# A change to a kernel

A Trainium2 kernel in raw Bass. Each change is traced through the code before it is run; then its result is given, and at the end why.

## The inputs

From the reference program:

~~~python
D_MODEL = 1024
BATCH = 1
SEQ = 256
DEPTH = 2
N_A_LAYERS = DEPTH // 2
N_B_LAYERS = DEPTH - N_A_LAYERS
N_HEADS = 8
HEAD_DIM = D_MODEL // N_HEADS
N_KV_HEADS = 2
HEAD_GROUP = N_HEADS // N_KV_HEADS
KV_DIM = N_KV_HEADS * HEAD_DIM
IDX_HEADS = 4
IDX_DIM = 64
IDX_TOPK_MAX = 256
DSA_Q_BLOCK = 128
MOBA_BLOCK = 256
MOBA_TOPK = 3
MOBA_Q_CHUNK = 16
N_GROUPS = 4
EXPERTS_PER_GROUP = 8
N_EXPERTS = N_GROUPS * EXPERTS_PER_GROUP
TOP_EXPERTS = 2
D_EXPERT = 512
MOE_ROW_BLOCK = 128
PLE_DIM = 256
ALPHA = (2.0 * DEPTH) ** 0.25
BETA = (8.0 * DEPTH) ** -0.25
LN_EPS = 1e-5
A_SPLITS = (D_MODEL, D_MODEL + KV_DIM, D_MODEL + 2 * KV_DIM,
            D_MODEL + 2 * KV_DIM + IDX_HEADS * IDX_DIM,
            D_MODEL + 2 * KV_DIM + IDX_HEADS * IDX_DIM + IDX_DIM)
A_COLS = A_SPLITS[-1] + IDX_HEADS
kernel_name = 'yoco_dsa_moba_hmoe_trunk'
_drawn_inputs = setup_inputs
def setup_inputs(seed: int = 0) -> dict:
    key = jax.random.key(seed)
    ks = jax.random.split(key, 18)
    f32 = jnp.float32
    def nrm(k, shape, scale):
        return jax.random.normal(k, shape, f32) * scale
    a_col_scale = jnp.concatenate([
        jnp.ones((D_MODEL + KV_DIM,), f32),
        jnp.full((KV_DIM,), BETA, f32),
        jnp.ones((A_COLS - D_MODEL - 2 * KV_DIM,), f32)])
    kv_col_scale = jnp.concatenate([jnp.ones((KV_DIM,), f32), jnp.full((KV_DIM,), BETA, f32)])
    return {
        'x': nrm(ks[0], (BATCH, SEQ, D_MODEL), 1.0),
        'p': nrm(ks[1], (DEPTH, BATCH, SEQ, PLE_DIM), 1.0),
        'w_in_a': nrm(ks[2], (N_A_LAYERS, D_MODEL, A_COLS), D_MODEL ** -0.5) * a_col_scale,
        'w_o_a': nrm(ks[3], (N_A_LAYERS, D_MODEL, D_MODEL), BETA * D_MODEL ** -0.5),
        'w_kv_shared': nrm(ks[4], (D_MODEL, 2 * KV_DIM), D_MODEL ** -0.5) * kv_col_scale,
        'w_q_b': nrm(ks[5], (N_B_LAYERS, D_MODEL, D_MODEL), D_MODEL ** -0.5),
        'w_o_b': nrm(ks[6], (N_B_LAYERS, D_MODEL, D_MODEL), BETA * D_MODEL ** -0.5),
        'w_router_group': nrm(ks[7], (DEPTH, D_MODEL, N_GROUPS), D_MODEL ** -0.5),
        'b_router_group': nrm(ks[8], (DEPTH, N_GROUPS), 0.01),
        'w_router_expert': nrm(ks[9], (DEPTH, D_MODEL, N_EXPERTS), D_MODEL ** -0.5),
        'b_router_expert': nrm(ks[10], (DEPTH, N_EXPERTS), 0.01),
        'w_gate': nrm(ks[11], (DEPTH, N_EXPERTS, D_MODEL, D_EXPERT), D_MODEL ** -0.5),
        'w_up': nrm(ks[12], (DEPTH, N_EXPERTS, D_MODEL, D_EXPERT), D_MODEL ** -0.5),
        'w_down': nrm(ks[13], (DEPTH, N_EXPERTS, D_EXPERT, D_MODEL), BETA * D_EXPERT ** -0.5),
        'w_ple': nrm(ks[14], (DEPTH, PLE_DIM, D_MODEL), BETA * PLE_DIM ** -0.5),
        'w_ple_gate': nrm(ks[15], (DEPTH, D_MODEL, D_MODEL), D_MODEL ** -0.5),
        'ln_g': 1.0 + nrm(ks[16], (DEPTH, 3, D_MODEL), 0.02),
        'ln_b': nrm(ks[17], (DEPTH, 3, D_MODEL), 0.02),
    }
def setup_inputs(seed=0):
    import zlib
    import numpy as np
    out = dict(_drawn_inputs(seed))
    spreads = {}
    factors = {'b_router_group': 7.02, 'b_router_expert': 6.751}
    for name, (base, spread) in spreads.items():
        noise = np.random.default_rng([zlib.crc32(name.encode()), seed]).standard_normal(out[name].shape)
        drawn = base * np.exp(spread * noise) if base else spread * noise
        out[name] = jnp.asarray(drawn.astype(out[name].dtype))
    for name, factor in factors.items():
        out[name] = (out[name] * factor).astype(out[name].dtype)
    return out
~~~

## The kernel

This version passes the check below. Parts that the changes do not touch are left out, as marked.

~~~python
from contextlib import ExitStack
import concourse.bass as bass
from concourse import mybir
ALU = mybir.AluOpType
ACT = mybir.ActivationFunctionType
F32 = mybir.dt.float32
I32 = mybir.dt.int32
AX_X = mybir.AxisListType.X
P = 128
T = 256
TB = T // P
D = 1024
KC = D // P
DEPTH = 2
HEADS, KV_HEADS, HD = 8, 2, 128
GROUP = HEADS // KV_HEADS
KV = KV_HEADS * HD
IDX_HEADS, IDX_DIM = 4, 64
TOPK = min(256, T // 4)
NG, EPG = 4, 8
NE = NG * EPG
F = 512
PLE = 256
PC = PLE // P
ALPHA = (2.0 * DEPTH) ** 0.25
EPS = 1e-5
SCALE = HD ** -0.5
NEG = -1e30
TAKEN = -3e38
AW = P + T
BLK = (slice(0, P), slice(P, AW))
# ... lines 32 to 44 left out
IQ0 = D + 2 * KV
IK0 = IQ0 + IDX_HEADS * IDX_DIM
# ... lines 47 to 53 stand in the diff
            return ctx.enter_context(nc.sbuf_tensor(name, shape, dt))
        def sem(name):
            return ctx.enter_context(nc.semaphore(name))
        bank = [ctx.enter_context(nc.psum_tensor(f"bank{i}", [P, 512], F32)) for i in range(8)]
        ring = sb("ring", [P, SLOTS, SLOT])
        h = sb("h", [P, TB, D])
        acc = sb("acc", [P, TB, D])
        hT = sb("hT", [P, KC, T])
        lnp = sb("lnp", [P, 2, D])
        lnrow = sb("lnrow", [1, D])
        scratch = sb("scratch", [P, SCRATCH])
# ... lines 65 to 71 stand in the diff
        dist = sb("dist", [P, AW])
        causal = sb("causal", [P, AW])
        iota = sb("iota", [P, CAP])
# ... lines 75 to 81 stand in the diff
        em = sb("em", [P, TB, NE])
        etmp = sb("etmp", [P, TB, NE])
# ... lines 84 to 89 left out
        at = [0]
        def view(n):
            at[0] += n
            assert at[0] <= SCRATCH
            return scratch[:, at[0] - n:at[0]]
        qT = view(HEADS * T).rearrange("p (h t) -> p h t", h=HEADS)
        kT = view(KV_HEADS * T).rearrange("p (h t) -> p h t", h=KV_HEADS)
        v = view(TB * KV).rearrange("p (b c) -> p b c", b=TB)
        iqT = view(2 * T).rearrange("p (h t) -> p h t", h=2)
        ikT = view(T)
        iw = view(TB * IDX_HEADS).rearrange("p (b h) -> p b h", b=TB)
# ... lines 101 to 110 stand in the diff
        pick = view(TB * P).rearrange("p (b e s) -> p b e s", b=TB, e=LANES)
        wpick = view(TB * P).rearrange("p (b e s) -> p b e s", b=TB, e=LANES)
# ... lines 113 to 118 left out
        at[0] = 0
        gate = view(4 * 512).rearrange("p (n c) -> p n c", n=4)
        gated = view(4 * 512).rearrange("p (n c) -> p n c", n=4)
        at[0] = 0
        psb = view(DEPTH * TB * PLE).rearrange("p (l b c) -> p l b c", l=DEPTH, b=TB)
        x_in, small_in, p_in = sem("x_in"), sem("small_in"), sem("p_in")
# ... lines 125 to 137 stand in the diff
        ple_dot, gate_dot, gate_sig = sem("ple_dot"), sem("gate_dot"), sem("gate_sig")
        mix_dot, out_sent = sem("mix_dot"), sem("out_sent")
        class Attention:
# ... lines 141 to 146 stand in the diff
                self.relued = sem(f"relued_{layer}")
                self.qk = sem(f"qk_{layer}")
                self.logits = sem(f"logits_{layer}")
                self.peak = sem(f"peak_{layer}")
                self.exps = sem(f"exps_{layer}")
                self.normed = sem(f"normed_{layer}")
                self.p_turn = sem(f"p_turn_{layer}")
                self.probT_ready = sem(f"probT_ready_{layer}")
                self.pv = sem(f"pv_{layer}")
                self.o_copied = sem(f"o_copied_{layer}")
# ... lines 157 to 173 left out
        attn = [Attention(layer) for layer in range(DEPTH)]
# ... lines 175 to 186 left out
        A_IDX = 0
        W_KV, W_Q, W_O, W_PLE = (1, 9), (2, 10), (4, 12), (6, 14)
        BEFORE = (6, 14, len(dense))
        TURN = BEFORE[0] % SLOTS
        assert all(n % SLOTS == TURN for n in BEFORE[:DEPTH]) and len(dense) - BEFORE[1] <= SLOTS
        def dense_slot(j):
            return ring[:, j % SLOTS, 0:dense[j][1] * dense[j][2]].rearrange("p (k n) -> p k n", n=dense[j][2])
        def dense_here(eng, j):
            eng.wait_ge(dense_landed[j % SLOTS], 16 * (j // SLOTS + 1))
# ... lines 196 to 208 left out
        def passes(eng, layer, group, new_round=None):
# ... lines 210 to 227 left out
        def _(sp):
            def load_dense(j):
                sp.dma_start(dense_slot(j), dense[j][0]).then_inc(dense_landed[j % SLOTS], 16)
            def load_expert(S, layer, first_group, c):
# ... lines 232 to 237 left out
                else:
                    r0 = (j - 2 * GATE_CHUNKS) * P
# ... lines 240 to 246 stand in the diff
                for c in range(SLOTS):
                    j = BEFORE[layer] + c - SLOTS
                    if j >= 0:
                        sp.wait_ge(dense_used, j + 1)
                    load_expert(S, layer, 0, c)
                with sp.Fori(0, NGRP // 2 - 1) as i:
                    for c in range(SLOTS, SLOTS + PAIR):
                        sp.wait_ge(S.used, i * PAIR + (c - SLOTS + 1))
# ... lines 255 to 260 left out
                with sp.If(top > CAP):
                    sp.wait_ge(S.used, NGRP * GCH)
                    sp.sem_inc(M.used, SLOTS)
                    with sp.Fori(0, ROUNDS - 1) as r:
                        with sp.Fori(0, NGRP // 2) as i:
                            for c in range(PAIR):
                                sp.wait_ge(M.used, r * (NGRP * GCH) + i * PAIR + (c + 1))
                                load_expert(M, layer, i * 2, c)
                    sp.wait_ge(M.used, SLOTS + (ROUNDS - 1) * NGRP * GCH)
# ... lines 270 to 276 stand in the diff
                           allow_small_or_imprecise_dtypes=True).then_inc(consts_ready, 1)
            nc.gpsimd.iota(dist[:, BLK[1]], [[1, T]], base=-P, channel_multiplier=-1,
# ... lines 279 to 283 left out
            nc.gpsimd.memset(ones[:, :], 1.0).then_inc(consts_ready, 1)
            for n in range(3 * DEPTH):
                for k, par in enumerate((ln_g, ln_b)):
                    rows = 2 * n + k
                    if rows:
                        pool.wait_ge(lnp_ready, rows)
# ... lines 290 to 312 stand in the diff
                    nc.scalar.copy(iqT, bank[4][:, :].rearrange("p (h t) -> p h t", h=2)).then_inc(A.idx_copied, 1)
                    nc.scalar.copy(ikT, bank[5][:, 0:T]).then_inc(A.idx_copied, 1)
# ... lines 315 to 358 stand in the diff
                act.wait_ge(r_exp_in, 2 * layer + 2)
                nc.scalar.activation(small[:, 40:42], small[:, 40:42], ACT.Exp).then_inc(r_exp, 1)
            def expert_group(S, n, g, turn, q, round_=None):
# ... lines 362 to 366 left out
                nc.scalar.activation(sig, bank[2][:, :], ACT.Sigmoid).then_inc(S.sigmoid, 1)
                act.wait_ge(S.mturn, n + 1)
                nc.scalar.copy(midT, bank[6][:, :].rearrange("p (c s) -> p c s", c=DOWN_CHUNKS)).then_inc(S.midT, 1)
# ... lines 370 to 401 stand in the diff
            V = nc.vector
            def link(ins):
# ... lines 404 to 433 stand in the diff
                    for n in range(IDX_HEADS):
                        if b == 0:
                            dve.wait_ge(A.relued, n + 1)
# ... lines 437 to 444 left out
                link(V.tensor_tensor(pen, pen, causal[:, :], ALU.add))
            def attention(layer, A):
# ... lines 447 to 493 stand in the diff
                    each = [P, TB, width]
                    link(V.tensor_tensor(tmp, values, wide(peak.unsqueeze(2), each), ALU.is_equal))
# ... lines 496 to 499 left out
                V.tensor_tensor(gtmp[:, :, :], g, wide(small[:, 34:36].unsqueeze(2), [P, TB, NG]),
                                ALU.subtract).then_inc(r_exp_in, 1)
# ... lines 502 to 530 left out
            def expert_group(S, n, g, turn, q, round_=None):
# ... lines 532 to 547 left out
                for k in range(4):
                    dve.wait_ge(S.comb, n * 4 + (k + 1))
                    a = acc[:, k // 2, (k % 2) * 512:(k % 2 + 1) * 512]
                    V.tensor_tensor(a, a, bank[k][:, :], ALU.add).then_inc(S.added, 1)
            def next_round(done):
                V.tensor_scalar(rank[:, :, :], rank[:, :, :], -float(CAP), None, ALU.add).then_inc(done, 1)
            dve.wait_ge(consts_ready, 5)
            link(V.tensor_scalar(ident[:, :], dist[:, BLK[0]], 0.0, None, ALU.is_equal))
# ... lines 556 to 610 stand in the diff
                    ins = mm(o, hT[:, k, b * P:(b + 1) * P], w[:, k, c0:c0 + n], start=(k == 0), stop=(k == KC - 1))
                return ins
            def index_scores(A):
                dense_here(pe, A_IDX)
# ... lines 615 to 695 stand in the diff
                mm(bank[5][:, NE:2 * NE], ones[:, :], assign[:, 0, :], start=True, stop=False)
                mm(bank[5][:, NE:2 * NE], tri[:, :], assign[:, 1, :], start=False, stop=True)
                for b in range(TB):
                    ins = mm(bank[5][:, 2 * NE:3 * NE], ones[:, :], assign[:, b, :], start=(b == 0), stop=(b == 1))
                ins.then_inc(ranked, 1)
            def expert_group(S, n, g, turn, q, round_=None):
# ... lines 702 to 745 left out
                for k in range(4):
                    b, half_ = k // 2, k % 2
# ... lines 748 to 795 stand in the diff
        arrays[f"in_{name}"] = a
        args.append(nc.dram_tensor(f"in_{name}", a.shape, mybir.dt.from_np(a.dtype), kind="ExternalInput").ap())
# ... lines 798 to 801 left out
~~~

## The check

Each version is built for the chip and then run in the instruction-level simulator with its race detector on. The run must end, and the outputs must be finite and agree with the reference within bounds. A version can fail by a data race, a semaphore race, a deadlock, NaN or inf, wrong values, a read of memory that it has not written, or a refusal by the build. The simulator fills memory that was never written with NaN and refuses most reads of bytes that still belong to an earlier tile.

## Change 1, to the kernel above

~~~diff
--- before.py
+++ after.py
@@ -47,7 +47,7 @@
 IW0 = IK0 + IDX_DIM
 A_COLS = IW0 + IDX_HEADS
 IDXW = A_COLS - IQ0
-def trunk(nc, x, p, w_in_a, w_o_a, w_kv, w_q_b, w_o_b, w_rg, b_rg, w_re, b_re,
+def trunk(nc, x, p, w_in_a, w_o_a, w_kv, w_q_b, w_o_b, w_router, b_router,
           w_gate, w_up, w_down, w_ple, w_pg, ln_g, ln_b, out):
     with ExitStack() as ctx:
         def sb(name, shape, dt=F32):
@@ -65,7 +65,6 @@
         pT = sb("pT", [P, DEPTH, PC, T])
         wr = sb("wr", [P, DEPTH, KC, NG + NE])
         brow = sb("brow", [1, DEPTH, NG + NE])
-        br = sb("br", [P, DEPTH, NG + NE])
         ident = sb("ident", [P, P])
         tri = sb("tri", [P, P])
         ones = sb("ones", [P, P])
@@ -75,7 +74,7 @@
         rev = sb("rev", [P, NE])
         small = sb("small", [P, 64])
         stats = sb("stats", [P, TB, 2, 6])
-        mv = sb("mv", [P, TB, 5])
+        mv = sb("mv", [P, TB, 4])
         lg = sb("lg", [P, TB, NG + NE])
         gsel = sb("gsel", [P, TB, NG])
         gtmp = sb("gtmp", [P, TB, NG])
@@ -101,10 +100,10 @@
         score = view(AW)
         pen = view(AW)
         bias = view(2 * AW).rearrange("p (n c) -> p n c", n=2)
-        prob = view(3 * AW).rearrange("p (n c) -> p n c", n=3)
-        probT = view(2 * AW).rearrange("p (n c) -> p n c", n=2)
+        prob = view(2 * AW).rearrange("p (n c) -> p n c", n=2)
+        probT = view(AW)
         top8 = view(8)
-        at[0] -= 7 * AW + 8
+        at[0] -= 5 * AW + 8
         relu = view(4 * AW).rearrange("p (n c) -> p n c", n=4)
         at[0] = 0
         xgT = view(KC * P).rearrange("p (k s) -> p k s", k=KC)
@@ -125,13 +124,11 @@
         row_in, lnp_ready = sem("row_in"), sem("lnp_ready")
         vs = sem("vector_step")
         consts_ready = sem("consts_ready")
-        bias_dot = sem("bias_dot")
         dense_landed = [sem(f"dense_landed{i}") for i in range(SLOTS)]
         dense_used = sem("dense_used")
         h_ready, turned = sem("h_ready"), sem("turned")
-        hT_a, hT_v = sem("hT_by_scalar"), sem("hT_by_vector")
+        hT_ready = sem("hT_ready")
         p_turned, pT_ready = sem("p_turned"), sem("pT_ready")
-        ln_stats, ln_scaled = sem("ln_stats"), sem("ln_scaled")
         routed, router_dot, ranked = sem("routed"), sem("router_dot"), sem("ranked")
         r_exp_in, r_exp = sem("router_exp_in"), sem("router_exp")
         max_ready = sem("max_ready")
@@ -141,6 +138,7 @@
             def __init__(self, layer):
                 self.idx_copied = sem(f"idx_copied_{layer}")
                 self.k_dot = sem(f"k_dot_{layer}")
+                self.q_dot = sem(f"q_dot_{layer}")
                 self.kv_copied = sem(f"kv_copied_{layer}")
                 self.q_copied = sem(f"q_copied_{layer}")
                 self.rel_dot = sem(f"rel_dot_{layer}")
@@ -240,7 +238,15 @@
                     src = w_down[layer, bass.ds(e0, LANES), r0:r0 + P, :].rearrange("e p n -> p e n")
                 dst = ring[:, (TURN + c) % SLOTS, :].rearrange("p (e n) -> p e n", e=LANES)
                 sp.dma_start(dst, src).then_inc(S.landed[(TURN + c) % SLOTS], 16)
-            for j in range(BEFORE[0]):
+            for b in range(TB):
+                sp.dma_start(h[:, b, :], x[0, b * P:(b + 1) * P, :]).then_inc(x_in, 16)
+            load_dense(A_IDX)
+            load_dense(W_KV[0])
+            sp.dma_start(wr[:, :, :, :], w_router).then_inc(small_in, 16)
+            sp.dma_start(brow[0:1, :, :], b_router).then_inc(small_in, 16)
+            for layer in range(DEPTH):
+                sp.dma_start(psb[:, layer, :, :], p[layer, 0, :, :].rearrange("(b p) c -> p b c", p=P)).then_inc(p_in, 16)
+            for j in range(W_Q[0], BEFORE[0]):
                 load_dense(j)
             for layer in range(DEPTH):
                 S, M = main[layer], more[layer]
@@ -270,7 +276,7 @@
                 for j in range(BEFORE[layer], BEFORE[layer + 1]):
                     sp.wait_ge(S.used, NGRP * GCH - SLOTS + j - BEFORE[layer] + 1)
                     load_dense(j)
-            sp.wait_ge(out_sent, 16 * TB)
+            sp.wait_ge(out_sent, 16 * 2 * TB)
         @block.gpsimd
         def _(pool):
             nc.gpsimd.iota(dist[:, BLK[0]], [[1, P]], base=0, channel_multiplier=-1,
@@ -290,23 +296,16 @@
                     pool.dma_start(lnrow[0:1, :], par[n // 3, n % 3:n % 3 + 1, :]).then_inc(row_in, 16)
                     pool.wait_ge(row_in, 16 * (rows + 1))
                     if n and k == 0:
-                        pool.wait_ge(h_ready, TB * n)
+                        pool.wait_ge(h_ready, 4 * n)
                     nc.gpsimd.partition_broadcast(lnp[:, k, :], lnrow[0:1, :]).then_inc(lnp_ready, 1)
         @block.scalar
         def _(act):
-            for b in range(TB):
-                act.dma_start(h[:, b, :], x[0, b * P:(b + 1) * P, :]).then_inc(x_in, 16)
-            for layer in range(DEPTH):
-                act.dma_start(psb[:, layer, :, :], p[layer, 0, :, :].rearrange("(b p) c -> p b c", p=P)).then_inc(p_in, 16)
-                act.dma_start(wr[:, layer, :, 0:NG], w_rg[layer].rearrange("(k p) n -> p k n", p=P)).then_inc(small_in, 16)
-                act.dma_start(wr[:, layer, :, NG:], w_re[layer].rearrange("(k p) n -> p k n", p=P)).then_inc(small_in, 16)
-            act.dma_start(brow[0:1, :, 0:NG], b_rg.rearrange("(a l) n -> a l n", a=1)).then_inc(small_in, 16)
-            act.dma_start(brow[0:1, :, NG:], b_re.rearrange("(a l) n -> a l n", a=1)).then_inc(small_in, 16)
             def copy_hT(event, first_bank):
-                for b in range(TB):
-                    act.wait_ge(turned, 4 * event + 2 * b + 1)
-                    nc.scalar.copy(hT[:, 0:4, b * P:(b + 1) * P],
-                                   bank[first_bank + 2 * b][:, :].rearrange("p (k t) -> p k t", k=4)).then_inc(hT_a, 1)
+                for m in range(4):
+                    b, j = divmod(m, 2)
+                    act.wait_ge(turned, 4 * event + m + 1)
+                    nc.scalar.copy(hT[:, 4 * j:4 * j + 4, b * P:(b + 1) * P],
+                                   bank[first_bank + m][:, :].rearrange("p (k t) -> p k t", k=4)).then_inc(hT_ready, 1)
             def attention(layer, A):
                 if layer == 0:
                     act.wait_ge(dense_used, A_IDX + 1)
@@ -315,44 +314,45 @@
                     nc.scalar.mul(iw, bank[5][:, T:T + TB * IDX_HEADS].rearrange("p (b h) -> p b h", b=TB),
                                   IDX_HEADS ** -0.5).then_inc(A.idx_copied, 1)
                     for n in range(IDX_HEADS):
-                        act.wait_ge(A.rel_dot, n + 1)
-                        nc.scalar.activation(relu[:, n, :], bank[4 + n][:, 0:AW], ACT.Relu,
+                        act.wait_ge(A.rel_dot, n // 2 + 1)
+                        nc.scalar.activation(relu[:, n, :], bank[n][:, 0:AW], ACT.Relu,
                                              scale=IDX_DIM ** -0.5).then_inc(A.relued, 1)
-                kb = 4 if layer == 0 else 6
                 act.wait_ge(A.k_dot, 1)
-                nc.scalar.copy(kT, bank[kb][:, :].rearrange("p (h t) -> p h t", h=2)).then_inc(A.kv_copied, 1)
+                nc.scalar.copy(kT, bank[6][:, :].rearrange("p (h t) -> p h t", h=2)).then_inc(A.kv_copied, 1)
                 act.wait_ge(dense_used, W_KV[layer] + 1)
-                nc.scalar.copy(v, bank[kb + 1][:, :].rearrange("p (b c) -> p b c", b=TB)).then_inc(A.kv_copied, 1)
-                for n in range(HEADS // 2):
-                    act.wait_ge(dense_used, W_Q[layer] + n // 2 + 1)
-                    nc.scalar.copy(qT[:, 2 * n:2 * n + 2, :],
-                                   bank[n][:, :].rearrange("p (h t) -> p h t", h=2)).then_inc(A.q_copied, 1)
+                nc.scalar.copy(v, bank[7][:, :].rearrange("p (b c) -> p b c", b=TB)).then_inc(A.kv_copied, 1)
+                if layer == 0:
+                    for n in range(DEPTH):
+                        act.wait_ge(p_turned, n + 1)
+                        nc.scalar.copy(pT[:, n, :, :], bank[4 + n][:, :].rearrange("p (k t) -> p k t", k=PC)).then_inc(pT_ready, 1)
+                def copy_q(n):
+                    if n % 4 < 3:
+                        act.wait_ge(A.q_dot, n // 4 * 3 + n % 4 + 1)
+                    else:
+                        act.wait_ge(dense_used, W_Q[layer] + n // 4 + 1)
+                    nc.scalar.copy(qT[:, n, :], bank[n % 4][:, 0:T]).then_inc(A.q_copied, 1)
                 def exps(n):
                     act.wait_ge(A.peak, 2 * n + 2)
                     for b in range(TB):
-                        nc.scalar.activation(prob[:, n % 3, BLK[b]], prob[:, n % 3, BLK[b]], ACT.Exp,
+                        nc.scalar.activation(prob[:, n % 2, BLK[b]], prob[:, n % 2, BLK[b]], ACT.Exp,
                                              bias=small[:, 2 * n + b:2 * n + b + 1],
                                              accum_out=small[:, 16 + 2 * n + b:17 + 2 * n + b]).then_inc(A.exps, 1)
-                def copies(n):
+                def copy_out(n):
+                    act.wait_ge(A.pv, n + 1)
+                    nc.scalar.copy(qT[:, n, :], bank[7][:, 0:T]).then_inc(A.o_copied, 1)
+                for n in range(4):
+                    copy_q(n)
+                exps(0)
+                for n in range(HEADS):
+                    if n:
+                        copy_out(n - 1)
+                    if n + 1 < HEADS:
+                        exps(n + 1)
+                    if n < 4:
+                        copy_q(4 + n)
                     act.wait_ge(A.p_turn, n + 1)
-                    if n >= 2:
-                        act.wait_ge(A.pv, n - 1)
-                    nc.scalar.copy(probT[:, n % 2, :], bank[4 + n % 2][:, 0:AW]).then_inc(A.probT_ready, 1)
-                def outs(n):
-                    act.wait_ge(A.pv, n + 1)
-                    nc.scalar.copy(hT[:, n, :], bank[6 + n % 2][:, 0:T]).then_inc(A.o_copied, 1)
-                for n in range(HEADS + 2):
-                    if n < HEADS:
-                        exps(n)
-                    if 1 <= n <= HEADS:
-                        copies(n - 1)
-                    if n >= 2:
-                        outs(n - 2)
-            def layer_norm(n):
-                for b in range(TB):
-                    act.wait_ge(ln_stats, TB * n + b + 1)
-                    nc.scalar.activation(h[:, b, :], acc[:, b, :], ACT.Identity, bias=mv[:, b, 3:4],
-                                         scale=mv[:, b, 2:3]).then_inc(ln_scaled, 1)
+                    nc.scalar.copy(probT, bank[6][:, 0:AW]).then_inc(A.probT_ready, 1)
+                copy_out(HEADS - 1)
             def router(layer):
                 act.wait_ge(r_exp_in, 2 * layer + 1)
                 nc.scalar.activation(gtmp[:, :, :], gtmp[:, :, :], ACT.Exp).then_inc(r_exp, 1)
@@ -370,32 +370,26 @@
                 down_done(act, S, n)
                 for k in range(2):
                     nc.scalar.copy(y[:, k * 512:(k + 1) * 512], bank[4 + k][:, :]).then_inc(S.y, 1)
-            act.wait_ge(p_turned, DEPTH)
-            for layer in range(DEPTH):
-                nc.scalar.copy(pT[:, layer, :, :], bank[6 + layer][:, :].rearrange("p (k t) -> p k t", k=PC)).then_inc(pT_ready, 1)
             copy_hT(0, 0)
             for layer in range(DEPTH):
                 attention(layer, attn[layer])
-                layer_norm(3 * layer)
                 copy_hT(1 + 3 * layer, 0)
                 router(layer)
                 passes(act, layer, expert_group)
-                layer_norm(3 * layer + 1)
                 copy_hT(2 + 3 * layer, 4)
-                for k in range(2):
-                    for b in range(TB):
-                        if b == 0:
-                            act.wait_ge(gate_dot, 2 * layer + k + 1)
-                        else:
-                            act.wait_ge(dense_used, W_PLE[layer] + k + 2)
-                        n = 2 * k + b
-                        nc.scalar.activation(gate[:, n, :], bank[4 + n][:, :], ACT.Sigmoid).then_inc(gate_sig, 1)
-                layer_norm(3 * layer + 2)
+                for m in range(4):
+                    if m < 2:
+                        act.wait_ge(gate_dot, 2 * layer + m + 1)
+                    else:
+                        act.wait_ge(dense_used, W_PLE[layer] + m)
+                    nc.scalar.activation(gate[:, m, :], bank[4 + m][:, :], ACT.Sigmoid).then_inc(gate_sig, 1)
                 if layer + 1 < DEPTH:
                     copy_hT(3 + 3 * layer, 0)
-            for b in range(TB):
-                act.wait_ge(h_ready, TB * 3 * DEPTH - TB + b + 1)
-                act.dma_start(out[0, b * P:(b + 1) * P, :], h[:, b, :]).then_inc(out_sent, 16)
+            for m in range(4):
+                b, j = divmod(m, 2)
+                act.wait_ge(h_ready, 4 * (3 * DEPTH - 1) + m + 1)
+                act.dma_start(out[0, b * P:(b + 1) * P, j * 512:(j + 1) * 512],
+                              h[:, b, j * 512:(j + 1) * 512]).then_inc(out_sent, 16)
         @block.vector
         def _(dve):
             steps = [0]
@@ -404,30 +398,23 @@
                 steps[0] += 1
                 ins.then_inc(vs, 1)
                 dve.wait_ge(vs, steps[0])
-            def copy_hT(event, first_bank):
-                for b in range(TB):
-                    dve.wait_ge(turned, 4 * event + 2 * b + 2)
-                    V.tensor_copy(hT[:, 4:8, b * P:(b + 1) * P],
-                                  bank[first_bank + 2 * b + 1][:, :].rearrange("p (k t) -> p k t", k=4)).then_inc(hT_v, 1)
-            def sum_block(b):
-                for k in range(2):
-                    link(V.bn_stats(stats[:, b, k, :], acc[:, b, k * 512:(k + 1) * 512]))
+            def stats_of(b, j):
+                link(V.bn_stats(stats[:, b, j, :], acc[:, b, j * 512:(j + 1) * 512]))
+            def layer_norm(n, b):
+                mean, var, dev, step = (mv[:, b, i:i + 1] for i in range(4))
                 link(V.bn_aggr(mv[:, b, 0:2], stats[:, b, :, :]))
-                var, dev, tmp = mv[:, b, 1:2], mv[:, b, 2:3], mv[:, b, 4:5]
                 link(V.tensor_scalar(var, var, EPS, None, ALU.add))
-                link(V.tensor_scalar(tmp.bitcast(I32), var.bitcast(I32), 1, None, ALU.logical_shift_right))
-                link(V.tensor_scalar(dev.bitcast(I32), tmp.bitcast(I32), -1.0, float(0x5F3759DF), ALU.mult, ALU.add))
+                link(V.tensor_scalar(step.bitcast(I32), var.bitcast(I32), 1, None, ALU.logical_shift_right))
+                link(V.tensor_scalar(dev.bitcast(I32), step.bitcast(I32), -1.0, float(0x5F3759DF), ALU.mult, ALU.add))
                 for _ in range(3):
-                    link(V.scalar_tensor_tensor(tmp, dev, var, dev, ALU.mult, ALU.mult))
-                    link(V.tensor_scalar(tmp, tmp, -0.5, 1.5, ALU.mult, ALU.add))
-                    link(V.tensor_tensor(dev, dev, tmp, ALU.mult))
-                V.scalar_tensor_tensor(mv[:, b, 3:4], mv[:, b, 0:1], -1.0, mv[:, b, 2:3], ALU.mult, ALU.mult).then_inc(ln_stats, 1)
-            def layer_norm(n):
+                    link(V.scalar_tensor_tensor(step, dev, var, dev, ALU.mult, ALU.mult))
+                    link(V.tensor_scalar(step, step, -0.5, 1.5, ALU.mult, ALU.add))
+                    link(V.tensor_tensor(dev, dev, step, ALU.mult))
                 dve.wait_ge(lnp_ready, 2 * n + 2)
-                for b in range(TB):
-                    dve.wait_ge(ln_scaled, TB * n + b + 1)
-                    link(V.tensor_tensor(h[:, b, :], h[:, b, :], lnp[:, 0, :], ALU.mult))
-                    V.tensor_tensor(h[:, b, :], h[:, b, :], lnp[:, 1, :], ALU.add).then_inc(h_ready, 1)
+                for j in range(2):
+                    c = slice(j * 512, (j + 1) * 512)
+                    link(V.scalar_tensor_tensor(h[:, b, c], acc[:, b, c], mean, lnp[:, 0, c], ALU.subtract, ALU.mult))
+                    V.scalar_tensor_tensor(h[:, b, c], h[:, b, c], dev, lnp[:, 1, c], ALU.mult, ALU.add).then_inc(h_ready, 1)
             def pick_keys(A):
                 dve.wait_ge(A.idx_copied, 3)
                 for b in range(TB):
@@ -447,47 +434,43 @@
                 if layer == 0:
                     pick_keys(A)
                 mask = pen if layer == 0 else causal[:, :]
-                def logits(n):
+                def softmax(n):
                     link(V.scalar_tensor_tensor(bias[:, n % 2, :], dist[:, :], 2.0 ** -(8 * (n + 1) / HEADS), mask,
                                                 ALU.mult, ALU.add))
                     dve.wait_ge(A.qk, n + 1)
-                    if n >= 3:
-                        dve.wait_ge(A.p_turn, n - 2)
-                    V.scalar_tensor_tensor(prob[:, n % 3, :], bank[n % 4][:, 0:AW], SCALE, bias[:, n % 2, :],
+                    if n >= 2:
+                        dve.wait_ge(A.p_turn, n - 1)
+                    V.scalar_tensor_tensor(prob[:, n % 2, :], bank[4 + n % 2][:, 0:AW], SCALE, bias[:, n % 2, :],
                                            ALU.mult, ALU.add).then_inc(A.logits, 1)
                     dve.wait_ge(A.logits, n + 1)
                     for b in range(TB):
-                        V.tensor_reduce(small[:, 2 * n + b:2 * n + b + 1], prob[:, n % 3, BLK[b]], AX_X, ALU.max,
+                        V.tensor_reduce(small[:, 2 * n + b:2 * n + b + 1], prob[:, n % 2, BLK[b]], AX_X, ALU.max,
                                         negate=True).then_inc(A.peak, 1)
-                def norms(n):
                     dve.wait_ge(A.exps, 2 * n + 2)
                     link(V.reciprocal(small[:, 32:34], small[:, 16 + 2 * n:18 + 2 * n]))
                     for b in range(TB):
-                        V.tensor_scalar(prob[:, n % 3, BLK[b]], prob[:, n % 3, BLK[b]], small[:, 32 + b:33 + b], None,
+                        V.tensor_scalar(prob[:, n % 2, BLK[b]], prob[:, n % 2, BLK[b]], small[:, 32 + b:33 + b], None,
                                         ALU.mult).then_inc(A.normed, 1)
                     dve.wait_ge(A.normed, 2 * n + 2)
-                for n in range(HEADS + 1):
-                    if n < HEADS:
-                        logits(n)
-                    if n:
-                        norms(n - 1)
-                for k in range(2):
-                    for b in range(TB):
+                for n in range(HEADS):
+                    softmax(n)
+                for b in range(TB):
+                    for j in range(2):
                         if b == 0:
-                            dve.wait_ge(mix_dot, 2 * layer + k + 1)
+                            dve.wait_ge(mix_dot, 2 * layer + j + 1)
                         else:
-                            dve.wait_ge(dense_used, W_O[layer] + k + 1)
-                        link(V.scalar_tensor_tensor(acc[:, b, k * 512:(k + 1) * 512], h[:, b, k * 512:(k + 1) * 512],
-                                                    ALPHA, bank[2 * k + b][:, :], ALU.mult, ALU.add))
-                        if k == 1:
-                            sum_block(b)
+                            dve.wait_ge(dense_used, W_O[layer] + j + 1)
+                        link(V.scalar_tensor_tensor(acc[:, b, j * 512:(j + 1) * 512], h[:, b, j * 512:(j + 1) * 512],
+                                                    ALPHA, bank[2 * b + j][:, :], ALU.mult, ALU.add))
+                        stats_of(b, j)
+                    layer_norm(3 * layer, b)
             def wide(a, shape):
                 return a.broadcast_to(shape)
             def router(layer):
                 full = [P, TB, NE]
                 dve.wait_ge(router_dot, layer + 1)
-                link(V.tensor_tensor(lg[:, :, :], bank[4][:, 0:TB * (NG + NE)].rearrange("p (b n) -> p b n", b=TB),
-                                     wide(br[:, layer:layer + 1, :], [P, TB, NG + NE]), ALU.add))
+                dve.wait_ge(h_ready, 4 * (3 * layer + 1))
+                link(V.tensor_copy(lg[:, :, :], bank[4][:, 0:TB * (NG + NE)].rearrange("p (b n) -> p b n", b=TB)))
                 g, e = lg[:, :, 0:NG], lg[:, :, NG:]
                 def argmax(values, onehot, tmp, width, peak):
                     link(V.tensor_reduce(peak, values, AX_X, ALU.max))
@@ -556,55 +539,46 @@
             link(V.tensor_scalar(tri[:, :], dist[:, BLK[0]], 0.0, None, ALU.is_gt))
             V.tensor_scalar(causal[:, :], dist[:, :], 0.0, NEG, ALU.is_gt, ALU.mult).then_inc(consts_ready, 1)
             dve.wait_ge(consts_ready, 6)
-            dve.wait_ge(bias_dot, 1)
-            link(V.tensor_copy(br[:, :, :], bank[5][:, 0:DEPTH * (NG + NE)].rearrange("p (l n) -> p l n", l=DEPTH)))
-            copy_hT(0, 0)
             for layer in range(DEPTH):
                 attention(layer, attn[layer])
-                layer_norm(3 * layer)
-                copy_hT(1 + 3 * layer, 0)
                 router(layer)
                 passes(dve, layer, expert_group, next_round)
                 for b in range(TB):
-                    sum_block(b)
-                layer_norm(3 * layer + 1)
-                copy_hT(2 + 3 * layer, 4)
-                for k in range(2):
-                    for b in range(TB):
-                        n = 2 * k + b
-                        dve.wait_ge(gate_sig, 4 * layer + n + 1)
-                        if n < 3:
-                            dve.wait_ge(ple_dot, 3 * layer + n + 1)
+                    for j in range(2):
+                        stats_of(b, j)
+                    layer_norm(3 * layer + 1, b)
+                for b in range(TB):
+                    for j in range(2):
+                        m = 2 * b + j
+                        dve.wait_ge(gate_sig, 4 * layer + m + 1)
+                        if m < 3:
+                            dve.wait_ge(ple_dot, 3 * layer + m + 1)
                         else:
                             dve.wait_ge(dense_used, W_PLE[layer] + 1)
-                        link(V.tensor_tensor(gated[:, n, :], bank[n][:, :], gate[:, n, :], ALU.mult))
-                        dve.wait_ge(h_ready, TB * (3 * layer + 2))
-                        link(V.scalar_tensor_tensor(acc[:, b, k * 512:(k + 1) * 512], h[:, b, k * 512:(k + 1) * 512],
-                                                    ALPHA, gated[:, n, :], ALU.mult, ALU.add))
-                        if k == 1:
-                            sum_block(b)
-                layer_norm(3 * layer + 2)
-                if layer + 1 < DEPTH:
-                    copy_hT(3 + 3 * layer, 0)
+                        link(V.tensor_tensor(gated[:, m, :], bank[m][:, :], gate[:, m, :], ALU.mult))
+                        dve.wait_ge(h_ready, 4 * (3 * layer + 1) + m + 1)
+                        link(V.scalar_tensor_tensor(acc[:, b, j * 512:(j + 1) * 512], h[:, b, j * 512:(j + 1) * 512],
+                                                    ALPHA, gated[:, m, :], ALU.mult, ALU.add))
+                        stats_of(b, j)
+                    layer_norm(3 * layer + 2, b)
         @block.tensor
         def _(pe):
             mm, transpose = nc.tensor.matmul, nc.tensor.transpose
-            def turn(event, first_bank):
-                for b in range(TB):
+            def turn(event, first_bank, b):
+                for j in range(2):
                     if event == 0:
                         pe.wait_ge(x_in, 16 * TB)
                     else:
-                        pe.wait_ge(h_ready, TB * (event - 1) + b + 1)
-                    for k in range(KC):
-                        ins = transpose(bank[first_bank + 2 * b + k // 4][:, (k % 4) * P:(k % 4 + 1) * P],
-                                        h[:, b, k * P:(k + 1) * P], ident[:, :])
-                        if k % 4 == 3:
-                            ins.then_inc(turned, 1)
-                pe.wait_ge(hT_a, TB * (event + 1))
-                pe.wait_ge(hT_v, TB * (event + 1))
-            def columns(o, w, c0, n):
+                        pe.wait_ge(h_ready, 4 * (event - 1) + 2 * b + j + 1)
+                    for k in range(4):
+                        ins = transpose(bank[first_bank + 2 * b + j][:, k * P:(k + 1) * P],
+                                        h[:, b, (4 * j + k) * P:(4 * j + k + 1) * P], ident[:, :])
+                    ins.then_inc(turned, 1)
+            def turned_here(event, b):
+                pe.wait_ge(hT_ready, 4 * event + 2 * b + 2)
+            def columns(o, w, c0, n, tokens=slice(0, T)):
                 for k in range(KC):
-                    ins = mm(o, w[:, k, c0:c0 + n], hT[:, k, :], start=(k == 0), stop=(k == KC - 1))
+                    ins = mm(o, w[:, k, c0:c0 + n], hT[:, k, tokens], start=(k == 0), stop=(k == KC - 1))
                 return ins
             def rows(o, w, b, c0, n):
                 for k in range(KC):
@@ -615,81 +589,114 @@
                 w = dense_slot(A_IDX)
                 for n in range(2):
                     columns(bank[4][:, n * T:(n + 1) * T], w, n * P, P)
-                for n in range(2):
-                    columns(bank[5][n * IDX_DIM:(n + 1) * IDX_DIM, 0:T], w, IK0 - IQ0, IDX_DIM)
+                for k in range(KC):
+                    for n in range(2):
+                        mm(bank[5][n * IDX_DIM:(n + 1) * IDX_DIM, 0:T], w[:, k, IK0 - IQ0:IW0 - IQ0], hT[:, k, :],
+                           start=(k == 0), stop=(k == KC - 1))
                 for b in range(TB):
                     ins = rows(bank[5][:, T + b * IDX_HEADS:T + (b + 1) * IDX_HEADS], w, b, IW0 - IQ0, IDX_HEADS)
                 ins.then_inc(dense_used, 1)
                 pe.wait_ge(A.idx_copied, 3)
-                for n in range(IDX_HEADS):
-                    part = slice(IDX_DIM * (n % 2), IDX_DIM * (n % 2 + 1))
+                for n in range(0, IDX_HEADS, 2):
                     for b in range(TB):
-                        ins = mm(bank[4 + n][:, BLK[b]], iqT[part, n // 2, b * P:(b + 1) * P],
-                                 ikT[part, 0:P * (b + 1)], start=True, stop=True)
+                        for i in range(2):
+                            part = slice(IDX_DIM * i, IDX_DIM * (i + 1))
+                            ins = mm(bank[n + i][:, BLK[b]], iqT[part, n // 2, b * P:(b + 1) * P],
+                                     ikT[part, 0:P * (b + 1)], start=True, stop=True)
                     ins.then_inc(A.rel_dot, 1)
-                pe.wait_ge(A.relued, 2)
-            def attention(layer, A):
+            def turn_p():
+                pe.wait_ge(p_in, 16 * DEPTH)
+                for layer in range(DEPTH):
+                    for k in range(PC):
+                        for b in range(TB):
+                            ins = transpose(bank[4 + layer][:, k * T + b * P:k * T + (b + 1) * P],
+                                            psb[:, layer, b, k * P:(k + 1) * P], ident[:, :])
+                    ins.then_inc(p_turned, 1)
+            def attention(layer, A, event):
                 if layer == 0:
+                    for b in range(TB):
+                        turned_here(event, b)
                     index_scores(A)
-                kb = 4 if layer == 0 else 6
-                dense_here(pe, W_KV[layer])
-                w = dense_slot(W_KV[layer])
-                for n in range(KV_HEADS):
-                    ins = columns(bank[kb][:, n * T:(n + 1) * T], w, n * P, P)
-                ins.then_inc(A.k_dot, 1)
-                for b in range(TB):
-                    ins = rows(bank[kb + 1][:, b * KV:(b + 1) * KV], w, b, KV, KV)
+                j = W_KV[layer]
+                dense_here(pe, j)
+                w = dense_slot(j)
+                for b in range(TB):
+                    tokens = slice(b * P, (b + 1) * P)
+                    turned_here(event, b)
+                    for n in range(KV_HEADS):
+                        ins = columns(bank[6][:, n * T + b * P:n * T + (b + 1) * P], w, n * P, P, tokens)
+                    if b == TB - 1:
+                        ins.then_inc(A.k_dot, 1)
+                    ins = rows(bank[7][:, b * KV:(b + 1) * KV], w, b, KV, KV)
                 ins.then_inc(dense_used, 1)
-                for n in range(HEADS):
+                if layer == 0:
+                    turn_p()
+                    pe.wait_ge(A.relued, IDX_HEADS)
+                def project_q(n):
                     j = W_Q[layer] + n // 4
                     if n % 4 == 0:
                         dense_here(pe, j)
-                    ins = columns(bank[n // 2][:, (n % 2) * T:(n % 2 + 1) * T], dense_slot(j), (n % 4) * P, P)
-                    if n % 4 == 3:
-                        ins.then_inc(dense_used, 1)
-                pe.wait_ge(A.kv_copied, 2)
-                pe.wait_ge(A.q_copied, HEADS // 2)
+                    if n >= 4:
+                        pe.wait_ge(A.q_copied, n - 3)
+                    ins = columns(bank[n % 4][:, 0:T], dense_slot(j), (n % 4) * P, P)
+                    ins.then_inc(dense_used if n % 4 == 3 else A.q_dot, 1)
                 def qk(n):
-                    if n >= 4:
-                        pe.wait_ge(A.logits, n - 3)
+                    pe.wait_ge(A.q_copied, n + 1)
+                    if n >= 2:
+                        pe.wait_ge(A.logits, n - 1)
                     for b in range(TB):
-                        ins = mm(bank[n % 4][:, BLK[b]], qT[:, n, b * P:(b + 1) * P],
+                        ins = mm(bank[4 + n % 2][:, BLK[b]], qT[:, n, b * P:(b + 1) * P],
                                  kT[:, n // GROUP, 0:P * (b + 1)], start=True, stop=True)
                     ins.then_inc(A.qk, 1)
                 def turn_prob(n):
                     pe.wait_ge(A.normed, 2 * n + 2)
-                    if n >= 2:
-                        pe.wait_ge(A.probT_ready, n - 1)
+                    if n:
+                        pe.wait_ge(A.probT_ready, n)
                     for k in range(3):
-                        ins = transpose(bank[4 + n % 2][:, k * P:(k + 1) * P], prob[:, n % 3, k * P:(k + 1) * P], ident[:, :])
+                        ins = transpose(bank[6][:, k * P:(k + 1) * P], prob[:, n % 2, k * P:(k + 1) * P], ident[:, :])
                     ins.then_inc(A.p_turn, 1)
                 def pv(n):
                     pe.wait_ge(A.probT_ready, n + 1)
-                    if n >= 2:
-                        pe.wait_ge(A.o_copied, n - 1)
-                    o, hd = bank[6 + n % 2], slice(n // GROUP * HD, (n // GROUP + 1) * HD)
-                    mm(o[:, 0:T], v[:, 0, hd], probT[:, n % 2, 0:T], start=True, stop=False)
-                    mm(o[:, P:T], v[:, 1, hd], probT[:, n % 2, T:AW], start=False, stop=True).then_inc(A.pv, 1)
-                for n in range(3):
-                    qk(n)
-                for n in range(HEADS + 1):
-                    if n < HEADS:
-                        turn_prob(n)
-                    if n + 3 < HEADS:
-                        qk(n + 3)
+                    if n:
+                        pe.wait_ge(A.o_copied, n)
+                    o, hd = bank[7], slice(n // GROUP * HD, (n // GROUP + 1) * HD)
+                    mm(o[:, 0:T], v[:, 0, hd], probT[:, 0:T], start=True, stop=False)
+                    mm(o[:, P:T], v[:, 1, hd], probT[:, T:AW], start=False, stop=True).then_inc(A.pv, 1)
+                def mix(m, heads):
+                    b, half_ = divmod(m, 2)
+                    dense_here(pe, W_O[layer] + half_)
+                    for n in heads:
+                        pe.wait_ge(A.o_copied, n + 1)
+                        ins = mm(bank[m][:, :], qT[:, n, b * P:(b + 1) * P], dense_slot(W_O[layer] + half_)[:, n, :],
+                                 start=(n == 0), stop=(n == HEADS - 1))
+                    return ins
+                for n in range(4):
+                    project_q(n)
+                pe.wait_ge(A.kv_copied, 2)
+                if layer == 0:
+                    pe.wait_ge(pT_ready, DEPTH)
+                qk(0)
+                for n in range(HEADS):
+                    if n + 1 < HEADS:
+                        qk(n + 1)
                     if n:
                         pv(n - 1)
-                pe.wait_ge(A.o_copied, HEADS)
-                for k in range(2):
-                    j = W_O[layer] + k
-                    dense_here(pe, j)
-                    for b in range(TB):
-                        rows(bank[2 * k + b][:, :], dense_slot(j), b, 0, 512).then_inc((mix_dot, dense_used)[b], 1)
-            def router(layer):
-                for b in range(TB):
+                    if n < 4:
+                        project_q(4 + n)
+                    else:
+                        pe.wait_ge(A.q_copied, n + 1)
+                        mix(n - 4, range(4))
+                    turn_prob(n)
+                pv(HEADS - 1)
+                for m in range(4):
+                    mix(m, range(4, HEADS)).then_inc((mix_dot, dense_used)[m // 2], 1)
+            def router(layer, event):
+                for b in range(TB):
+                    turned_here(event, b)
+                    o = bank[4][:, b * (NG + NE):(b + 1) * (NG + NE)]
                     for k in range(KC):
-                        ins = mm(bank[4][:, b * (NG + NE):(b + 1) * (NG + NE)], hT[:, k, b * P:(b + 1) * P],
-                                 wr[:, layer, k, :], start=(k == 0), stop=(k == KC - 1))
+                        mm(o, hT[:, k, b * P:(b + 1) * P], wr[:, layer, k, :], start=(k == 0), stop=False)
+                    ins = mm(o, ones[0:1, :], brow[0:1, layer, :], start=False, stop=True)
                 ins.then_inc(router_dot, 1)
                 pe.wait_ge(routed, layer + 1)
                 mm(bank[5][:, 0:NE], tri[:, :], assign[:, 0, :], start=True, stop=True)
@@ -748,48 +755,45 @@
                     mm(bank[k][:, :], pickT[:, b * P:(b + 1) * P], y[:, half_ * 512:(half_ + 1) * 512],
                        start=True, stop=True).then_inc(S.comb, 1)
             pe.wait_ge(consts_ready, 6)
-            pe.wait_ge(small_in, 16 * (2 * DEPTH + 2))
-            mm(bank[5][:, 0:DEPTH * (NG + NE)], ones[0:1, :], brow[0:1, :, :].rearrange("p l n -> p (l n)"),
-               start=True, stop=True).then_inc(bias_dot, 1)
-            pe.wait_ge(p_in, 16 * DEPTH)
+            for b in range(TB):
+                turn(0, 0, b)
             for layer in range(DEPTH):
-                for k in range(PC):
-                    for b in range(TB):
-                        ins = transpose(bank[6 + layer][:, k * T + b * P:k * T + (b + 1) * P],
-                                        psb[:, layer, b, k * P:(k + 1) * P], ident[:, :])
-                ins.then_inc(p_turned, 1)
-            pe.wait_ge(pT_ready, DEPTH)
-            turn(0, 0)
-            for layer in range(DEPTH):
-                attention(layer, attn[layer])
-                turn(1 + 3 * layer, 0)
-                router(layer)
+                event = 3 * layer
+                attention(layer, attn[layer], event)
+                pe.wait_ge(small_in, 32)
+                for b in range(TB):
+                    turn(event + 1, 0, b)
+                router(layer, event + 1)
                 passes(pe, layer, expert_group)
                 dense_here(pe, W_PLE[layer])
-                for k in range(2):
-                    for b in range(TB):
-                        for c in range(PC):
-                            ins = mm(bank[2 * k + b][:, :], pT[:, layer, c, b * P:(b + 1) * P],
-                                     dense_slot(W_PLE[layer])[:, c, k * 512:(k + 1) * 512], start=(c == 0), stop=(c == PC - 1))
-                        if k * TB + b < 3:
-                            ins.then_inc(ple_dot, 1)
-                        else:
-                            ins.then_inc(dense_used, 1)
-                turn(2 + 3 * layer, 4)
-                for k in range(2):
-                    j = W_PLE[layer] + 1 + k
-                    dense_here(pe, j)
-                    for b in range(TB):
-                        rows(bank[4 + 2 * k + b][:, :], dense_slot(j), b, 0, 512).then_inc((gate_dot, dense_used)[b], 1)
+                for m in range(4):
+                    b, j = divmod(m, 2)
+                    for c in range(PC):
+                        ins = mm(bank[m][:, :], pT[:, layer, c, b * P:(b + 1) * P],
+                                 dense_slot(W_PLE[layer])[:, c, j * 512:(j + 1) * 512], start=(c == 0), stop=(c == PC - 1))
+                    ins.then_inc(ple_dot if m < 3 else dense_used, 1)
+                turn(event + 2, 4, 0)
+                for b in range(TB):
+                    turned_here(event + 2, b)
+                    for j in range(2):
+                        dense_here(pe, W_PLE[layer] + 1 + j)
+                        rows(bank[4 + 2 * b + j][:, :], dense_slot(W_PLE[layer] + 1 + j), b, 0, 512)\
+                            .then_inc((gate_dot, dense_used)[b], 1)
+                        if b == 0 and j == 0:
+                            turn(event + 2, 4, 1)
+                    if layer + 1 < DEPTH and b == 1:
+                        turn(event + 3, 0, 0)
                 if layer + 1 < DEPTH:
-                    turn(3 + 3 * layer, 0)
-INPUTS = ["x", "p", "w_in_a", "w_o_a", "w_kv_shared", "w_q_b", "w_o_b", "w_router_group", "b_router_group",
-          "w_router_expert", "b_router_expert", "w_gate", "w_up", "w_down", "w_ple", "w_ple_gate", "ln_g", "ln_b"]
+                    turn(event + 3, 0, 1)
+INPUTS = ["x", "p", "w_in_a", "w_o_a", "w_kv_shared", "w_q_b", "w_o_b", "w_router", "b_router", "w_gate", "w_up", "w_down", "w_ple", "w_ple_gate", "ln_g", "ln_b"]
 def kernel(**inputs):
     import numpy as np
     import concourse.bacc as bacc
     from concourse.bass_utils import run_bass_kernel_spmd
     nc = bacc.Bacc("TRN2", target_bir_lowering=False, num_devices=1)
+    w = np.concatenate([inputs["w_router_group"], inputs["w_router_expert"]], axis=2)
+    inputs["w_router"] = w.reshape(DEPTH, KC, P, NG + NE).transpose(2, 0, 1, 3)
+    inputs["b_router"] = np.concatenate([inputs["b_router_group"], inputs["b_router_expert"]], axis=1)[None]
     arrays, args = {}, []
     for name in INPUTS:
         a = np.ascontiguousarray(inputs[name])
~~~

### Trace

1. Hunks in order.
- Signature: `w_router, b_router` replace four arguments; `br` goes; `mv` shrinks to 4 columns.
- Scratch: `prob` has 2 slots, `probT` 1, and the rewind is `5 * AW + 8`.
- Semaphores: `bias_dot`, `hT_a`, `hT_v`, `ln_stats`, `ln_scaled` go; `hT_ready` and `q_dot` arrive.
- SP now issues x, router and p loads; `out_sent` is expected at 64.
- Pool waits `h_ready` at `4 * n`.
- Scalar: all hT copies, a new attention order, no layer norm.
- Vector: `softmax`, `stats_of`, per-block `layer_norm`, no bias add.
- Tensor: per-block `turn`, `project_q`, early `mix`, `turn_p`, bias by matmul.
- Host: router weights packed.

2. Inputs. `w.reshape(DEPTH, KC, P, NG + NE).transpose(2, 0, 1, 3)` is [128,2,8,36], the shape of `wr`; `b_router` is [1,2,36], the shape of `brow`. Argument order equals `INPUTS`. `small_in` gets two DMAs, 32, and PE waits 32. `p_in` and `x_in` are waited at their full totals of 32, so no partial count is used.

3. Dense slots. Initial loads are 0, 1, then 2 to 5, the same set as before. `dense_used` increments: index 1, KV 2, q at n=3 and n=7 gives 3 and 4, `mix` m=2,3 gives 5 and 6, PLE 7, gate b=1 gives 8 and 9. Waits: `W_Q[layer] + n // 4 + 1` = 3, 4; `W_O[layer] + j + 1` = 5, 6; `W_PLE[layer] + m` for m=2,3 = 8, 9. All agree. A slot is freed by its b=1 use, after its b=0 use.

4. Scratch overlap. `relu` (4 AW) covers `bias` and `prob` exactly; `probT` and `top8` lie beyond. Does a `bias` write hit live `relu`? `pick_keys` runs first on Vector and its final add is linked. `psb` holds floats 0 to 1023, inside `qT`. The first `copy_q` waits `q_dot`, which PE raises after `turn_p`, so the transposes of `psb` have been done; `kT` starts at 2048. Closed.

5. Index scores. Two groups are open at once in bank 5: n=0 on partitions 0-63, n=1 on 64-127, both with `start=(k == 0)`. Does the second start erase the first's bits? The Trainium skill's PSUM page gives the cleared region as bank times the quadrants written, and calls groups in different quadrants independent. These take quadrants 0-1 and 2-3. The `iw` rows start afterwards, when both groups are finished.
The score matmuls alternate row halves, but into banks n and n+1, so differing row tiles write different banks. `rel_dot` sits on the last; TensorE matmuls complete in program order, so `n // 2 + 1` (1,1,2,2) is sound. Banks 0-3 held transposes, and `turned_here` for both blocks came first.

6. KV and p. Bank 6 receives columns `n * T + b * P`, four groups filling 512; `k_dot` fires on the last. Scalar then copies k, v, p. `turn_p` writes banks 4 and 5, already read because PE waited `idx_copied` 3. Before `qk(0)` writes bank 4 PE waits `pT_ready` 2, and before `project_q(0)` writes bank 0 it waits `relued` 4.

7. Attention loop by hand. n=0: PE does `qk(0)`, `qk(1)`, `project_q(4)` (needs `q_copied` 1), `turn_prob(0)`. Scalar does q 0-3, `exps(0)`, `exps(1)`, `copy_q(4)`, then waits `p_turn` 1. `exps(1)` needs Vector's head 1, which needs `qk` 2 and head 0 normed; neither waits on Scalar's later work. PE reaches `project_q(4)` without Scalar's `exps(1)`.
n=4: `qk(5)` needs `q_copied` 6 and `logits` 4. `pv(3)` needs `probT_ready` 4, from Scalar trip 3. `mix(0, range(4))` needs `o_copied` 4; Scalar trip 4 begins with `copy_out(3)`. Then `turn_prob(4)`. Vector's head 5 waits `p_turn` 4, from trip 3. No cycle.
n=7: no `qk`; `pv(6)`, `mix(3)`, `turn_prob(7)`, then `pv(7)` and the second halves. Scalar ends with `copy_out(7)`.

8. Reuse in that loop. `prob` slot n%2 is rewritten after `p_turn` n-1, covering head n-2. Bank 4+n%2 waits `logits` n-1. Bank 6 waits `probT_ready` n; bank 7 waits `o_copied` n. The single `probT` is rewritten in Scalar trip n after `copy_out(n-1)` waited `pv` n. `qT[:, n]` is overwritten with the output only after `pv`, hence after `qk(n)`.

9. Early `mix`. Bank m last held q head 4+m; `pe.wait_ge(A.q_copied, n + 1)` at n=4+m covers that copy. `start` happens at head 0 only, and nothing else writes bank m before heads 4-7 are added. Vector reads `bank[2 * b + j]`, which is bank m, so the mapping holds.

10. Norms. The algebra is (acc-mean)*g, then times dev plus b: correct. The first op is linked, the second raises `h_ready`, four per norm. Waits: `turn` uses 4*(event-1)+2b+j+1; the router uses 4*(3*layer+1); Pool uses 4n; gated uses 4*(3*layer+1)+m+1; output uses 20+m+1. Each matches. `lnp` is replaced only after all four second ops.
The overwrite of h in norm 3*layer+2, block 0, follows `gate_sig` 2, raised after block 0 was transposed and multiplied; block 1 follows likewise.

11. Router. The K=1 matmul `ones[0:1, :]` by `brow[0:1, layer, :]` closes each group with `stop=True`; operands start at partition 0. Block 1's start clears bits, not block 0's finished data. Bank 4's last reader, head 6 logits, precedes `h_ready`. `tensor_copy` to `lg` is linked.

12. Tail. `turn(event + 2, 4, 0)` fills banks 4 and 5; `turned_here` waits their copies before gate rows rewrite them. `turn(event + 2, 4, 1)` fills 6 and 7, waited likewise. `turn(event + 3, 0, 0)` writes banks 0 and 1 after block 0's norm, so Vector has read PLE results m=0,1. Could Scalar overwrite hT block 0 early? Its `turned` wait follows the block 1 rows on PE. Layer 1's bank 6 follows h_ready of block 1, after all `gate_sig`. While PE reads hT block 0, Scalar writes block 1: strided but disjoint bytes.

13. Left out: the body of `passes` and most of the expert group, including what orders `S.added` with the acc reads and with PLE writes to banks 0-3; those printed neighbours keep the old order, but the lines themselves are unseen.

14. Weighing: no fault followed to a failure. The riskiest new access is the accumulation left open in bank m across heads, closed by `pe.wait_ge(A.q_copied, n + 1)` and the sole `start=(n == 0)`; next is the pair of open groups in bank 5, held apart by quadrant. The forecast is a pass.

Verdict before the run: it passes the check (chance of passing: 83 in 100).

### Result

The version passed the check.

## Why change 1 passed

A near version failed with a data race:

~~~text
RaceCondition: Single-core race (core 0)
WRITE(hT) without proper synchronization with prior op READ(hT) which is PE instruction #180, but this WRITE is only synchronized with PE instructions through #179.
Prior Instruction I-3127 :  PE Matmult wait:S[q_copied_0]>=2 out=[dt.float32@bank1_set:[[512, 128], [1, 256]]] in=[dt.float32@hT_set:[[2048, 128], [1, 256]], dt.float32@ring_set+12416:[[32768, 128], [1, 128]]] start_tensor_calc=True stop_tensor_calc=False tile_size=(128, 128) tile_position=(0, 0) 
Current Instruction I-975 : ACT TensorCopy wait:S[pv_0]>=1 out=[dt.float32@hT_set:[[2048, 128], [1, 256]]] in=[dt.float32@bank7_set:[[512, 128], [1, 256]]]  update:S[o_copied_0]++1
~~~

From that version to this one:

~~~diff
--- before.py
+++ after.py
@@ -340,5 +340,5 @@
                 def copy_out(n):
                     act.wait_ge(A.pv, n + 1)
-                    nc.scalar.copy(hT[:, n, :], bank[7][:, 0:T]).then_inc(A.o_copied, 1)
+                    nc.scalar.copy(qT[:, n, :], bank[7][:, 0:T]).then_inc(A.o_copied, 1)
                 for n in range(4):
                     copy_q(n)
@@ -668,5 +668,5 @@
                     for n in heads:
                         pe.wait_ge(A.o_copied, n + 1)
-                        ins = mm(bank[m][:, :], hT[:, n, b * P:(b + 1) * P], dense_slot(W_O[layer] + half_)[:, n, :],
+                        ins = mm(bank[m][:, :], qT[:, n, b * P:(b + 1) * P], dense_slot(W_O[layer] + half_)[:, n, :],
                                  start=(n == 0), stop=(n == HEADS - 1))
                     return ins
~~~

The near version broke where a head's output is stored while queries are still being projected. On PE, trip 1 runs `pv(0)` and then `project_q(5)`; trips 2 and 3 still run `project_q(6)` and `project_q(7)`. Each of them reads every chunk of `hT` through `columns`. `copy_out(0)` waits only `A.pv` 1, which says nothing about those later matmuls.

The passing line is `nc.scalar.copy(qT[:, n, :], bank[7][:, 0:T])`. The last reader of `qT[:, n, :]` before it is `qk(n)`, issued on PE ahead of `pv(n)`; the Trainium skill's TensorE page states that matmuls complete in program order. `mix` then reads the same slice after `pe.wait_ge(A.o_copied, n + 1)`.

The near version wrote `hT[:, n, :]`. Its message names I-3127, waiting `q_copied_0` >= 2 and writing bank 1: that is `project_q(5)` at k = 0, reading `hT` as PE #180. I-975 waits `pv_0` >= 1, so it is ordered only through #179. From the code, copies 0, 1 and 2 are exposed in this way; copy 3 follows `pv(3)`, issued after `project_q(7)`.

The deciding rule comes from the message and the code: an overwrite of bytes that another engine reads needs a wait that covers the last reader of those bytes there.

The trace in hindsight. The forecast was right. Step 8 decided it: "overwritten with the output only after `pv`, hence after `qk(n)`" puts the store after the last reader of its target, which is what the near version lacks. It did not set the alternative target, `hT`, against the `project_q` calls still to come, but the printed kernel does not need that. The counts hold on recount: `dense_used` 1 to 9, `rel_dot` waits 1, 1, 2, 2, `q_copied` 5 + m before `mix`, and `h_ready` 20 + m + 1 at the output. Step 13 left the body of `passes` and most of the expert group unseen; the result settles for the checker that their order with the accumulator and banks 0-3 still holds. What a chip does is not run.

To carry over. When a change interleaves a projection with the stage that stores its results, check each store's target against the projections still to be issued: a wait on one matmul covers only the PE reads up to it.
